# A change to a kernel

A Trainium2 kernel in raw Bass. Each change is traced through the code before it is run; then its result is given, and at the end why.

## The inputs

From the reference program:

~~~python
D_MODEL = 1024
BATCH = 1
SEQ = 256
DEPTH = 2
HG_HEADS = 4
HG_DK = 128
HG_DV = 128
HG_F = HG_HEADS * HG_DK
HG_V = HG_HEADS * HG_DV
HG_CHUNK = 64
SB_HEADS = 8
SB_DH = 64
SB_W = SB_HEADS * SB_DH
SB_BLOCK = 128
PEER_HEADS = 8
PEER_NKEYS = 128
PEER_N = PEER_NKEYS * PEER_NKEYS
PEER_DKEY = 128
PEER_TOPK = 16
PEER_TOK_BLOCK = 16
DN_ALPHA = (2.0 * DEPTH) ** 0.25
DN_BETA = (8.0 * DEPTH) ** -0.25
LN_EPS = 1e-5
RMS_EPS = 1e-6
IN_SIZES = (HG_F, HG_F, HG_V, HG_V, SB_W, SB_W, SB_W, D_MODEL, D_MODEL)
IN_WIDTH = sum(IN_SIZES)
IN_SPLITS = tuple(int(s) for s in np.cumsum(IN_SIZES)[:-1])
GRID_W = 64
CTX_LEN = 256
N_MIXERS = 2
N_HEADS = 16
N_KV_HEADS = 4
HEAD_DIM = D_MODEL // N_HEADS
GROUP = N_HEADS // N_KV_HEADS
Q_DIM = N_HEADS * HEAD_DIM
KV_DIM = N_KV_HEADS * HEAD_DIM
WINDOW = 128
BLOCK = 128
ROPE_THETA = 10000.0
ROPE_QUARTER = HEAD_DIM // 4
CONV_WIDTH = 3
D_FF = 2816
N_MOD = 9
NEG_INF = -1e30
HALF_STEP = 0.5
_drawn_inputs = setup_inputs
def setup_inputs(seed=0):
    out = dict(first_inputs(seed))
    for name, value in second_inputs(seed + 1).items():
        if name != "x":
            out[name + "_2"] = value
    return out
def setup_inputs(seed=0):
    import zlib
    import numpy as np
    out = dict(_drawn_inputs(seed))
    spreads = {}
    factors = {'b_ada': 4.563, 'lb_logits': 8.0, 'hg_norm_g': 32.316, 'attn_sink_2': 8.0}
    for name, (base, spread) in spreads.items():
        noise = np.random.default_rng([zlib.crc32(name.encode()), seed]).standard_normal(out[name].shape)
        drawn = base * np.exp(spread * noise) if base else spread * noise
        out[name] = jnp.asarray(drawn.astype(out[name].dtype))
    for name, factor in factors.items():
        out[name] = (out[name] * factor).astype(out[name].dtype)
    return out
~~~

## The kernel

This version passes the check below. Parts that the changes do not touch are left out, as marked.

~~~python
import math
from contextlib import ExitStack
import numpy as np
import concourse.bass as bass
from concourse import mybir
F32 = mybir.dt.float32
U32 = mybir.dt.uint32
F32R = mybir.dt.float32r
ALU = mybir.AluOpType
ACT = mybir.ActivationFunctionType
AX_X = mybir.AxisListType.X
P = 128
D = 1024
KC = D // P
SEQ = 256
TT = SEQ // P
DEPTH = 2
DN_ALPHA = (2.0 * DEPTH) ** 0.25
# ... lines 19 to 22 left out
SB_DH = 64
PEER_HEADS = 8
TOPK = 16
# ... lines 26 to 28 left out
D_FF = 2816
FC = D_FF // P
HD = 64
# ... lines 32 to 34 left out
QUARTERS = 4
# ... lines 36 to 45 left out
        self.sem = sem
        self.base = 0
    def at(self, k):
        return self.base + k
# ... lines 50 to 52 left out
    def tick(self, ins):
        ins.then_inc(self.count.sem, 1)
        self.n += 1
        self.count.base = self.n
    def wait(self):
        self.eng.wait_ge(self.count.sem, self.n)
    def link(self, ins):
        self.tick(ins)
        self.wait()
# ... lines 62 to 84 left out
        self.name, self.n, self.each, self.cols, self.last = name, n, chunks, cols, last
        self.source, self.split, self.first, self.index = source, split, first, index
# ... lines 87 to 99 left out
    def add(self, name, n, chunks, cols, source, split=True, last=None):
        assert n >= 2
        first = sum(g.n for g in self.groups)
# ... lines 103 to 107 left out
    def end(self):
        self.now += 1
    def group(self, after=0):
        at = self.now + after
# ... lines 112 to 124 left out
        at = g.starts(t, 2 * half)
# ... lines 126 to 140 left out
        left = n - f - 2
        done = f + 2
# ... lines 143 to 162 left out
    def split_hi(self, act, tile, quarters=range(QUARTERS)):
        if tile is None:
            return
        g, t, parity, turn = tile
# ... lines 167 to 173 left out
    def split_lo(self, dve, tile, quarters=range(QUARTERS)):
        if tile is None:
            return
        g, t, parity, _ = tile
# ... lines 178 to 186 left out
        parity, at = g.place(j, turn)
# ... lines 188 to 203 left out
        first, step = cols.start // 512, cols.step // 512
# ... lines 205 to 212 left out
DOWN_TILES = 6
def down_tiles(w):
    def source(t, c0, c1):
        unit, at = 2 * t + c0 // 4, c0 % 4
# ... lines 217 to 222 left out
def _build(nc, ctx, a, out):
    def sb(name, shape, dt=F32):
        return ctx.enter_context(nc.sbuf_tensor(name, shape, dt))
    def signal(name):
        return Signal(ctx.enter_context(nc.semaphore(name)))
# ... lines 228 to 230 left out
    x_tok = sb("x_tok", [P, TT, D])
    z_tok = sb("z_tok", [P, TT, D])
    y_tok = sb("y_tok", [P, TT, D])
    hT_hi = sb("hT_hi", [P, KC, SEQ], F32R)
    hT_lo = sb("hT_lo", [P, KC, SEQ], F32R)
    hT = (hT_hi, hT_lo)
    ident = sb("ident", [P, P])
    tri = sb("tri", [P, P])
    before = sb("before", [P, P])
# ... lines 240 to 246 left out
    adacol = sb("adacol", [P, DEPTH, 48])
    modcol = sb("modcol", [P, DEPTH, 72, 2])
    scol = sb("scol", [P, KC])
    bcol = sb("bcol", [P, KC])
    lbcol = sb("lbcol", [P, DEPTH, 2, HG_HEADS])
    stat = sb("stat", [P, 64])
    eps = sb("eps", [P, 1])
    ln_eps = sb("ln_eps", [P, 1])
    rows = sb("rows", [P, 3, D])
    context_kT = sb("context_kT", [P, 4, SEQ])
    context_v = sb("context_v", [P, TT, NKV * HD])
    ps = ctx.enter_context(nc.psum_tensor("ps", [P, 4, 1024], F32))
    arena, parts, side = None, None, None
# ... lines 260 to 262 left out
    def begin_parts(name, size, dt=F32R, side_size=0):
# ... lines 264 to 266 left out
        if side_size:
            side = inner.enter_context(nc.sbuf_tensor(f"side_{name}", [P, side_size], F32))
        parts = None
        if size:
            parts = inner.enter_context(nc.sbuf_tensor(f"parts_{name}", [P, size], dt))
    def begin_stretch(name, arena_size, parts_size, side_size=0):
# ... lines 273 to 275 left out
        arena = outer.enter_context(nc.sbuf_tensor(f"arena_{name}", [P, arena_size], F32))
# ... lines 277 to 279 left out
        at, out_ = 0, []
# ... lines 281 to 296 left out
    vec_step = signal("vec_step")
    act_step = signal("act_step")
    loaded = signal("loaded")
# ... lines 300 to 302 left out
    vec_ready = signal("vec_ready")
    act_ready = signal("act_ready")
    cols_ready = signal("cols_ready")
    halves_landed = [ctx.enter_context(nc.semaphore(f"half_landed_{k}")) for k in range(4)]
    GR = 8
    row_landed = [signal(f"rows_landed_{s}") for s in range(GR)]
    row_used = signal("row_used")
    turned = signal("turned")
# ... lines 311 to 329 left out
    expd = signal("exponentials_made")
    normalised = signal("normalised")
# ... lines 332 to 338 stand in the diff
    hidden_made = signal("hidden_made")
    merged = signal("merged")
    merged_rounded = signal("merged_rounded")
    merged_split = signal("merged_split")
    ln_variance = signal("ln_variance_made")
    ln_rooted = signal("ln_rooted")
    x_renewed = signal("x_renewed")
# ... lines 346 to 356 left out
    x_rooted = signal("x_rooted")
    x_normed = signal("x_normed")
    pair_turned = signal("pair_turned")
    pair_modulated = signal("pair_modulated")
    pair_split = signal("pair_split")
    gate_columns_made = signal("gate_columns_made")
    gate_row_made = signal("gate_row_made")
    gate_row_kept = signal("gate_row_kept")
# ... lines 365 to 367 left out
    weights = WeightStream(raw, w_hi, w_lo, halves_landed, hi_made, lo_made, used, whole_used)
# ... lines 369 to 402 left out
        at = MOD_BESIDE * l
# ... lines 404 to 424 left out
    V_BMOD = 0
    V_LB, V_HGG = 0, 8
    V_NG, V_CW = 16, 112
    V_LNG, V_LNB = 80, 72
# ... lines 429 to 461 left out
        def _(pe):
            pe.wait_ge(loaded.sem, loaded.base)
            for g, n in enumerate(group_rows):
                pe.transpose(ps[:, 0, g * P:g * P + n], vrows[0:n, g, :], ident[0:n, 0:n]) \
                    .then_inc(pe_done.sem, 1)
        @block.scalar
        def _(act):
            act.wait_ge(vec_ready.sem, vec_ready.at(1))
            for k, at in enumerate((V_C, V_C2, V_CCTX)):
                ins = act.activation(cond[:, :, k], vcol[:, 0, at:at + 8], ACT.Silu)
            ins.then_inc(act_ready.sem, 1)
# ... lines 473 to 499 left out
        def _(act):
            s = Steps(act, act_step)
            s.link(act.activation(lbcol[:, 1, 0, :], lbcol[:, 1, 0, :], ACT.Sigmoid, scale=-1.0))
        @block.vector
        def _(dve):
            dve.wait_ge(act_step.sem, act_step.base)
            for l in range(DEPTH):
                dve.tensor_scalar(lbcol[:, l, 1, :], lbcol[:, l, 0, :], -1.0, 1.0,
                                  ALU.mult, ALU.add)
# ... lines 509 to 523 left out
    def project_features(pe, t, bank, x_parts, j=None, turn=None, arrive=None):
        g = weights.group()
        last = sum(g.each) - 1
        if j is None:
            j, turn = t % 2, t // 2
        for start, n, parts in weights.sections(pe, t, j, turn):
# ... lines 530 to 539 left out
        for start, n, parts in weights.sections(pe, t, t % 2, t // 2):
# ... lines 541 to 549 left out
        last = sum(g.each) - 1
        for start, n, parts in weights.sections(pe, t, t % 2, t // 2):
# ... lines 552 to 584 left out
        dst, bias = adacol[:, l, :], vcol[:, 0, V_BADA + 48 * l:V_BADA + 48 * (l + 1)]
        row = arena[:, 0:1024].rearrange("k (u n) -> k u n", u=2)
        weights.begin(f"ada{l}")
        ahead = weights.first_tile(weights.group(1))
        with nc.Block(no_gpsimd_drain=True) as block:
            @block.sync
            def _(sp):
                weights.feed(sp)
# ... lines 593 to 633 left out
    def modulated_features(src, scale, shift, full, gain=None):
        normed = y_tok
# ... lines 636 to 694 left out
    def context_norm(scale, shift, gain, full, experts, heads):
        normed = y_tok
        with nc.Block(no_gpsimd_drain=True) as block:
# ... lines 698 to 725 left out
            def _(dve):
# ... lines 727 to 731 left out
                dve.reciprocal(stat[:, 4:6], stat[:, 2:4]).then_inc(vec_ready.sem, 1)
# ... lines 733 to 739 left out
    def broadcast_row(pe, column, unit):
        for c in range(KC):
            mm = pe.matmul(ps[:, unit, c * P:(c + 1) * P], column(c).to_broadcast([P, P]), ident[:],
                           start=True, stop=True)
        return mm
    def input_projection(l, qa, sg, km, ia, ga, qb, kb, vb, B, cleared):
# ... lines 746 to 749 left out
        with nc.Block(no_gpsimd_drain=True) as block:
            @block.sync
            def _(sp):
                weights.feed(sp)
# ... lines 754 to 762 left out
            def _(act):
                for t in range(n):
                    split_ahead(act=act, tile=(t, t % 2, t // 2))
                    if t == 1:
                        product_wait(act, t)
                        act.activation(sg.rearrange("p h t -> p (h t)"), ps[:, t % 2, :], ACT.Sigmoid)
                        act.activation(km.rearrange("p h t -> p (h t)"), ps[:, t % 2, :],
                                       ACT.Sigmoid, scale=-1.0).then_inc(unit_free[t % 2].sem, 1)
# ... lines 771 to 780 left out
            def _(dve):
                def scale_gates():
# ... lines 783 to 785 left out
                                          ALU.mult)
                    for h in range(HG_HEADS):
# ... lines 788 to 793 stand in the diff
                    split_ahead(dve=dve, tile=(t, t % 2, t // 2))
                    if t == 1:
# ... lines 796 to 824 left out
            def _(sp):
                weights.feed(sp)
            @block.tensor
            def _(pe):
                for t in range(4):
                    unit_wait(pe, t % 2, t // 2)
                    project_features(pe, t, blocks_of(t % 2), hT)
# ... lines 832 to 839 left out
            def _(dve):
                for t in range(4):
                    split_ahead(dve=dve, tile=(t, t % 2, t // 2))
# ... lines 843 to 912 left out
        def end(self):
            for signal_ in (sb_scored, sb_logged, sb_lost, sb_summed, sb_left, sb_weighed, sb_valued,
                            sb_kept):
                signal_.base += self.GROUPS
# ... lines 917 to 920 left out
        ahead = weights.first_tile(weights.group(1))
        with nc.Block(no_gpsimd_drain=True) as block:
            @block.sync
            def _(sp):
                beside.feed(sp)
# ... lines 926 to 1118 left out
        def _(sp):
            load_rows(sp, l, 0)
            weights.feed(sp)
# ... lines 1122 to 1178 left out
        gain, offset = ln_cols(V_LNG, 1, l, 0), ln_cols(V_LNB, 2, l, 0)
        normed = y_tok
        @block.sync
        def _(sp):
            weights.feed(sp)
# ... lines 1184 to 1282 left out
    def ln_cols(at, group, l, k):
        first = at + (2 * l + k) * KC
        return vcol[:, group, first:first + KC]
# ... lines 1286 to 1405 left out
        def end_phase(self):
            self.first += self.tiles
            for signal_ in (mod_rows, mod_turned, mod_copied):
                signal_.base += self.tiles
            if self.first == weights.group().n:
                weights.end()
# ... lines 1412 to 1443 left out
    def peer_select(l, sc, best, bestf, cand, pos, p12, eq, sel, index, gate):
# ... lines 1445 to 1461 left out
        pairs = weights.group().n // 2
        tiles, mod_tensor, mod_scalar = modulation_programs(
            l, rows[:, 0, :].rearrange("k (u n) -> k u n", u=2))
        with nc.Block(no_gpsimd_drain=True) as block:
            @block.sync
            def _(sp):
                weights.feed(sp)
            @block.tensor
            def _(pe):
                mod_tensor(pe)
            @block.scalar
            def _(act):
                for t in range(TT):
                    mod_scalar(act, t * (pairs // 2), pairs if t else pairs // 2)
                    act.wait_ge(vec_ready.sem, vec_ready.at(t + 1))
                    act.activation(gate[:, t], gate[:, t], ACT.Exp).then_inc(act_ready.sem, 1)
            @block.vector
            def _(dve):
                v = Steps(dve, vec_step)
                for t in range(TT):
# ... lines 1482 to 1500 left out
                    v.wait()
# ... lines 1502 to 1528 left out
                    dve.tensor_tensor(top, top, m, ALU.subtract).then_inc(vec_ready.sem, 1)
# ... lines 1530 to 1536 left out
                dst, bias = modcol[:, l, 72 - 4 * tiles:], vcol[:, 1 + l, V_BMOD + 72 - 4 * tiles:V_BMOD + 72]
# ... lines 1538 to 1543 left out
        mod_turned.base += tiles
        weights.end()
    HEADS = 2 * TT * PEER_HEADS
# ... lines 1547 to 1557 stand in the diff
            self.helped = HEADS // 2 if l else HEADS - 5
# ... lines 1559 to 1567 stand in the diff
            end = HEADS * TOPK
            upto = min(end, (self.done + heads) * TOPK + GR)
            at = self.fetched
            half_way = end // 2
            for slot in range(at, upto):
                left = slot - GR
                if left < 0:
                    gp.wait_ge(row_used.sem, row_used.at(slot + 1))
                elif self.by_tensor(left):
                    gp.wait_ge(row_summed.sem, row_summed.at(self.tensor_before(left) + 1))
                else:
                    gp.wait_ge(row_used.sem, row_used.at(GR + self.vector_before(left) + 1))
                k = slot % half_way
                gp.indirect_dma_start(
                    self.grow[:, slot % GR, :], None, self.tables[slot // half_way],
                    bass.IndirectOffsetOnAxis(ap=self.index[:, k:k + 1], axis=0)) \
                  .then_inc(row_landed[slot % GR].sem, 16)
            self.fetched = upto
        def enter_tile(self, dve, q):
            up, t = q // (HEADS // 2), q // PEER_HEADS % TT
            dve.wait_ge(row_used.sem, row_used.at(GR + self.vector_before(q * TOPK)))
# ... lines 1589 to 1612 stand in the diff
                        + row_landed[k % GR].at(16 * (q * TOPK // GR + k // GR + 1)))
        def use(self, dve, head, first, last, turn=0):
            q = self.done + head
            up = q // (HEADS // 2)
            each = TOPK - SHARED if q >= self.helped else TOPK
# ... lines 1618 to 1622 left out
            if first == 0 and up:
                dve.wait_ge(row_used.sem, turn * each + row_used.at(GR + self.vector_before(q * TOPK)))
                dve.tensor_copy(self.cell, self.acts[:, at]).then_inc(dots_kept.sem, 1)
                dve.wait_ge(dots_kept.sem, turn + dots_kept.at(q + 2))
            for k in range(first, last):
                slot = q * TOPK + k
# ... lines 1629 to 1632 left out
                if up:
                    dve.wait_ge(row_used.sem,
                                turn * each + row_used.at(GR + self.vector_before(slot)))
                    dve.scalar_tensor_tensor(out=self.tile, in0=row, scalar=cell,
                                             in1=self.tile, op0=ALU.mult, op1=ALU.add) \
                       .then_inc(row_used.sem, 1)
                else:
                    dve.tensor_tensor_reduce(row, row, self.tile, 1.0, 0.0,
                                             ALU.mult, ALU.add, cell).then_inc(row_used.sem, 1)
            if last == TOPK and not up:
                dve.wait_ge(row_used.sem, turn * TOPK + row_used.at(GR + (q + 1) * TOPK))
                dve.tensor_copy(self.acts[:, at], self.cell).then_inc(dots_kept.sem, 1)
        def end_phase(self, heads):
            self.done += heads
        def shared_cells(self, act, q, turn):
            at = bass.ds(turn * TOPK + q % (HEADS // 2) * TOPK, TOPK)
            before = self.tensor_before(q * TOPK)
            if before or not isinstance(turn, int):
                act.wait_ge(row_summed.sem, turn * SHARED + row_summed.at(before))
# ... lines 1652 to 1665 stand in the diff
                    cols = slice(half * 512, (half + 1) * 512)
                    mm = pe.matmul(ps[:, t, cols], self.diagonals[:, r, :],
                                   self.grow[:, k % GR, cols], start=opens and r == 0, stop=True,
                                   skip_group_check=True)
                mm.then_inc(row_summed.sem, 1)
        def alone(self, heads):
            pieces = []
            head = 0
            while head < heads:
# ... lines 1675 to 1681 stand in the diff
                def _(dve):
                    for head, n in pieces:
                        if (self.done + head) % PEER_HEADS == 0:
# ... lines 1685 to 1707 stand in the diff
            with nc.Block(no_gpsimd_drain=True) as block:
                @block.scalar
                def _(act):
                    act.activation(self.acts, self.acts, ACT.Gelu).then_inc(act_ready.sem, 1)
                @block.vector
                def _(dve):
                    v = Steps(dve, vec_step)
                    dve.wait_ge(act_ready.sem, act_ready.at(1))
                    v.link(dve.tensor_tensor(self.acts, self.acts,
                                             self.gate.rearrange("p t h k -> p (t h k)"), ALU.mult))
            act_ready.base += 1
        def end(self):
            assert self.done == HEADS
            row_used.base += self.vector_before(HEADS * TOPK)
            row_summed.base += self.tensor_before(HEADS * TOPK)
# ... lines 1723 to 1729 stand in the diff
        if experts is not None:
# ... lines 1731 to 1765 stand in the diff
            @block.sync
            def _(sp):
                weights.feed(sp)
            fetching(block, experts, heads)
            @block.tensor
            def _(pe):
                def tile(t, j, turn):
                    unit_wait(pe, j, turn)
                    project_features(pe, t, blocks_of(j), h, j, turn)
                in_pairs(11, pe, tile)
# ... lines 1776 to 1798 left out
    def token_gate_up(block, name, hff, silu, prod, entry):
        weights.begin(f"gu_{name}")
        @block.sync
        def _(sp):
            weights.feed(sp)
# ... lines 1804 to 1843 left out
    def gate_columns(dve, gate, gain, weight):
        dve.scalar_tensor_tensor(out=bcol[:], in0=gate, scalar=weight, in1=gain,
                                 op0=ALU.mult, op1=ALU.mult).then_inc(gate_columns_made.sem, 1)
# ... lines 1847 to 1855 left out
        normed = y_tok
# ... lines 1857 to 1941 left out
    def load_root_table(act):
        act.activation(stat[:, 60:61], eps[:], ACT.Sqrt)
# ... lines 1944 to 1962 left out
        cols = slice(g * width, (g + 1) * width)
# ... lines 1964 to 1984 left out
        parts = [h.rearrange("p (c t) -> p c t", t=SEQ) for h in hff]
        with nc.Block(no_gpsimd_drain=True) as block:
            @block.sync
            def _(sp):
                weights.feed(sp)
# ... lines 1990 to 2005 left out
            def _(dve):
                gate_columns(dve, *row)
                for t in range(DOWN_TILES):
                    if t // 2 < heads:
                        experts.use(dve, t // 2, 8 * (t % 2), 8 * (t % 2) + 8)
# ... lines 2011 to 2019 left out
        parts = [h.rearrange("p (c t) -> p c t", t=SEQ) for h in hff]
        last = DOWN_TILES - 1
        made = hidden_made.base - 11
        @block.sync
        def _(sp):
            weights.feed(sp)
        @block.tensor
        def _(pe):
            for t in range(DOWN_TILES):
                if t < 3:
                    pe.wait_ge(hidden_made.sem, made + min(11, 4 * t + 4))
                project_down(pe, t, parts, 2)
# ... lines 2032 to 2059 left out
            def _(sp):
                weights.feed(sp)
            fetching(block, experts, heads)
            @block.tensor
            def _(pe):
                gate_row(pe)
                for t in range(2):
                    unit_wait(pe, t, 0)
                    project_tokens(pe, t, tiles_of(t), h)
            @block.scalar
            def _(act):
                for t in range(2):
                    split_ahead(act=act, tile=(t, t, 0))
                    copy_tile(act, t)
                    squares(act, t, 512)
            @block.vector
            def _(dve):
                gate_columns(dve, *row)
                for t in range(2):
                    split_ahead(dve=dve, tile=(t, t, 0))
                    experts.use(dve, 0, 8 * t, 8 * t + 8)
# ... lines 2081 to 2085 left out
    def token_out(block, name, h, ready=None):
        weights.begin(name)
        @block.sync
        def _(sp):
            weights.feed(sp)
        @block.tensor
        def _(pe):
            for t in range(2):
                project_tokens(pe, t, tiles_of(2 + t), h, arrive=None if t else ready)
        @block.scalar
        def _(act):
            load_root_table(act)
            for t in range(2):
                split_ahead(act=act, tile=(t, t, 0), quarters=range(HI_EARLY if t else QUARTERS))
                product_wait(act, t)
                keep_squares(act, 2 + t, t, 512)
        @block.vector
        def _(dve):
            for t in range(2):
                split_ahead(dve=dve, tile=(t, t, 0), quarters=range(LO_EARLY if t else QUARTERS))
                product_wait(dve, t)
                keep_gated(dve, 2 + t, t, 512)
# ... lines 2108 to 2110 left out
    def context_add(parts_y, experts, heads):
        with nc.Block(no_gpsimd_drain=True) as block:
            fetching(block, experts, heads)
            @block.scalar
            def _(act):
                act.wait_ge(vec_ready.sem, vec_ready.at(1))
                act.activation(stat[:, 2:4], stat[:, 0:2], ACT.Sqrt, bias=eps[:], scale=1.0 / D) \
                   .then_inc(act_ready.sem, 1)
            @block.vector
            def _(dve):
                v = Steps(dve, vec_step)
                sums = stat[:, 32:40].rearrange("p (t g) -> p t g", g=4)[:, :, 0:parts_y]
                dve.tensor_reduce(stat[:, 0:2], sums, AX_X, ALU.add).then_inc(vec_ready.sem, 1)
# ... lines 2124 to 2138 left out
            def _(act):
                root_of_sums(act)
            @block.vector
            def _(dve):
                sum_squares(dve, parts_y)
                add_scaled(dve, Steps(dve, vec_step))
# ... lines 2145 to 2152 left out
    def mod_cols(l, k, s):
        return modcol[:, l, k * KC:(k + 1) * KC, s]
    def gain_cols(l, k):
        at = V_NG + (l * 6 + k) * KC
        return vcol[:, 3, at:at + KC]
# ... lines 2158 to 2160 left out
    def enter(parts_y, l, k, gain, weight):
        (full,) = carve((KC, SEQ))
        return token_norm(parts_y, mod_cols(l, k + 1, 0), lambda c: modcol[:, l, k * KC + c, 0:1],
                          gain_cols(l, gain), full,
                          (mod_cols(l, k + 2, 0), gain_cols(l, gain + 1), weight))
    def ffn(name, parts_y, l, k, gain):
        begin_stretch(f"ffn_{name}", 2048, 2 * D_FF * TT)
# ... lines 2168 to 2174 stand in the diff
        h, hff = carve((KC, SEQ), (D_FF * TT,), of=parts)
        silu = rows[:, 0, :].rearrange("p (u n) -> p u n", u=2)
        context_norm_in(l, k, gain, h, experts, heads[0])
        gate_up(name, (h,), (hff,), silu, experts, heads[1])
        down(name, (hff,), experts, heads[2], (mod_cols(l, k + 2, 1), gain_cols(l, gain + 1), 0.5))
# ... lines 2180 to 2183 left out
        at = V_CW + k * KC + c
# ... lines 2185 to 2189 left out
            def _(sp):
                weights.feed(sp)
            fetching(block, experts, heads)
            @block.tensor
            def _(pe):
                for t in range(6):
                    unit_wait(pe, t % 2, t // 2)
                    project_features(pe, t, blocks_of(t % 2), h)
# ... lines 2198 to 2244 left out
        pieces = (slice(0, 4), slice(4, 6), slice(6, 8))
        FIRST = 4
        @block.sync
        def _(sp):
            weights.feed(sp)
        arrive, row_kept = entry(block)
        @block.tensor
        def _(pe):
            for t in range(6):
                unit_wait(pe, t % 2, t // 2)
                if t == 1:
                    row_kept(pe)
                project_features(pe, t, blocks_of(t % 2), hT, arrive=None if t else arrive)
# ... lines 2258 to 2363 left out
    def rotate(dve, v, t, heads, out_, src, cos, sin, tmp, halves=(0, 1)):
# ... lines 2365 to 2380 left out
            def _(sp):
                weights.feed(sp)
# ... lines 2383 to 2394 left out
            def _(act):
                for t in range(2):
                    split_ahead(act=act, tile=(t, t, 0))
# ... lines 2398 to 2511 left out
    def window_attention(block, qkT, rot, rotate_late, kzT, vx, vz, s, pT, band, sink, less_sink):
        STAGES = NQ
        first_tile = weights.first_tile(weights.group())
        late = ps[:, 3, 512:1024]
# ... lines 2516 to 2613 left out
        def _(dve):
# ... lines 2615 to 2626 left out
            def normalise(k):
# ... lines 2628 to 2635 left out
            def keep_sums(k):
# ... lines 2637 to 2639 left out
                src = ps[:, 3, pair % 2 * 512:(pair % 2 + 1) * 512]
                v.link(dve.tensor_copy(hi, src))
                dve.tensor_tensor(lo, src, hi.bitcast(F32), ALU.subtract) \
                   .then_inc(cols_ready.sem, 1)
# ... lines 2644 to 2668 left out
        def ready(pe, pair):
            pe.wait_ge(cols_ready.sem, features + pair + 1)
        return ready
    ada_modulation(0)
    for l in range(DEPTH):
        begin_stretch(f"layer{l}", 11264, 4096, 1024)
        (qa, sg, km, ia, ga, qb, kb, vb, work) = carve(
# ... lines 2676 to 2683 stand in the diff
        o = y_tok[:, 0, :].rearrange("p (t n) -> p t n", t=TT)
        weights.begin(f"beside{l}")
        at = 4 * ADA_FIRST
# ... lines 2687 to 2694 left out
        Y, L, S = [ap[:, 0:2 * StickBreaking.WIDTH].rearrange("p (n w) -> p n w", n=2)
                   for ap in (sg.rearrange("p h t -> p (h t)"), y_tok[:, 0, :], y_tok[:, 1, :])]
# ... lines 2697 to 2699 left out
        _, gates = carve((4096,), (2 * KC, SEQ))
        gate_projection(l, gates)
        hf_tok, index, gate, small, rest = carve((TT, D), (TT, PEER_HEADS, TOPK),
# ... lines 2703 to 2725 left out
        experts = Experts(l, hf_tok, flat_index, gate, grow, acts, small)
# ... lines 2727 to 2730 left out
        else:
            context_ffn("z10", 1, 0, 0, experts, (1, 5, 3, 1))
            h, kz = carve((KC, SEQ), (TT, 2 * NKV, HD), of=parts)
            context_norm_in(1, 3, 2, h, experts, 1)
# ... lines 2735 to 2744 stand in the diff
    begin_stretch("attention", 14592, 0)
    entry = enter(left, 1, 3, 2, 1.0)
    scores, qk, rot, vx, qkT, cos, sin, tmp, band, sink, less_sink, pT = carve(
# ... lines 2748 to 2819 left out
~~~

## The check

Each version is built for the chip and then run in the instruction-level simulator with its race detector on. The run must end, and the outputs must be finite and agree with the reference within bounds. A version can fail by a data race, a semaphore race, a deadlock, NaN or inf, wrong values, a read of memory that it has not written, or a refusal by the build. The simulator fills memory that was never written with NaN and refuses most reads of bytes that still belong to an earlier tile.

## Change 1, to the kernel above

~~~diff
--- before.py
+++ after.py
@@ -332,7 +332,7 @@
     summed = signal("summed")
     dots_kept = signal("dots_kept")
     cells_kept = signal("cells_kept")
-    sum_kept = signal("sum_kept")
+    gate_used = signal("gate_row_used")
     diagonal_made = signal("diagonal_made")
     row_summed = signal("row_summed_by_tensor")
     tile_in_psum = signal("tile_in_psum")
@@ -788,6 +788,8 @@
                         ins = dve.tensor_scalar(sg[:, h, :], sg[:, h, :], lbcol[:, l, 1, h:h + 1],
                                                 lbcol[:, l, 0, h:h + 1], ALU.mult, ALU.add)
                     ins.then_inc(forget_scaled.sem, 1)
+                if l:
+                    renew(dve, Steps(dve, vec_step), 1)
                 for ap in cleared:
                     dve.memset(ap, 0.0)
                 for t in range(n):
@@ -1547,11 +1549,14 @@
     EXPERT_UNIT = 2
     SHARE = 4
     SHARED = TOPK // SHARE
+    SHARED_AT = 1
     class Experts:
         def __init__(self, l, hf_tok, index, gate, grow, acts, small):
             self.hf_tok, self.index, self.gate, self.grow, self.acts = hf_tok, index, gate, grow, acts
             self.y = hf_tok
             self.tile = ps[:, EXPERT_UNIT, :]
+            self.own_last = l > 0
+            self.last_tile = ps[:, EXPERT_UNIT + 1, :] if self.own_last else self.tile
             self.tables = [a[name].rearrange("l n d -> (l n) d") for name in ("peer_u", "peer_v")]
             self.cell = small[:, 32:48]
             self.done, self.fetched = 0, 0
@@ -1559,9 +1564,9 @@
             self.cells = small[:, 48:64]
             self.diagonals = parts[:, 0:SHARED * P].rearrange("p (r n) -> p r n", r=SHARED)
         def by_tensor(self, slot):
-            return slot // TOPK >= self.helped and slot % SHARE == SHARE - 1
+            return slot // TOPK >= self.helped and slot % SHARE == SHARED_AT
         def tensor_before(self, slot):
-            return max(0, slot - self.helped * TOPK) // SHARE
+            return max(0, slot - self.helped * TOPK + SHARE - 1 - SHARED_AT) // SHARE
         def vector_before(self, slot):
             return slot - self.tensor_before(slot)
         def fetch(self, gp, heads):
@@ -1589,24 +1594,18 @@
             n = q // PEER_HEADS
             if not up:
                 ins = dve.tensor_copy(self.tile, self.hf_tok[:, t, :])
+            elif t and self.own_last:
+                dve.wait_ge(gate_row_kept.sem, gate_row_kept.at(1))
+                self.tile = self.last_tile
+                ins = dve.memset(self.tile, 0.0)
             else:
                 if t:
-                    self.keep_sum(dve, t - 1, q)
+                    dve.tensor_copy(self.y[:, t - 1, :], self.tile).then_inc(tile_in_psum.sem, 1)
                     dve.wait_ge(tile_in_psum.sem, tile_in_psum.at(n + 1))
                     n += 1
                 ins = dve.memset(self.tile, 0.0)
             ins.then_inc(tile_in_psum.sem, 1)
             dve.wait_ge(tile_in_psum.sem, tile_in_psum.at(n + 1))
-        def keep_sum(self, dve, t, q):
-            if q > self.helped:
-                dve.wait_ge(row_summed.sem, row_summed.at(self.tensor_before(q * TOPK)))
-                dve.tensor_copy(self.y[:, t, :], self.tile).then_inc(sum_kept.sem, 1)
-                sum_kept.base += 1
-                dve.wait_ge(sum_kept.sem, sum_kept.at(0))
-                ins = dve.tensor_tensor(self.y[:, t, :], self.y[:, t, :], ps[:, t, :], ALU.add)
-            else:
-                ins = dve.tensor_copy(self.y[:, t, :], self.tile)
-            ins.then_inc(tile_in_psum.sem, 1)
         def landed(self, eng, q, k, turn):
             eng.wait_ge(row_landed[k % GR].sem,
                         turn * (16 * TOPK // GR)
@@ -1652,14 +1651,13 @@
             act.copy(self.cells, self.acts[:, at]).then_inc(cells_kept.sem, 1)
             act.wait_ge(cells_kept.sem, turn + cells_kept.at(q - self.helped + 1))
             for r in range(SHARED):
-                k = r * SHARE + SHARE - 1
+                k = r * SHARE + SHARED_AT
                 act.activation(self.diagonals[:, r, :], ident[:], ACT.Copy,
                                scale=self.cells[:, k:k + 1]).then_inc(diagonal_made.sem, 1)
-        def shared_rows(self, pe, q, turn):
-            opens = isinstance(turn, int)
+        def shared_rows(self, pe, q, turn, opens):
             t, before = q // PEER_HEADS % TT, self.tensor_before(q * TOPK)
             for r in range(SHARED):
-                k = r * SHARE + SHARE - 1
+                k = r * SHARE + SHARED_AT
                 pe.wait_ge(diagonal_made.sem, turn * SHARED + diagonal_made.at(before + r + 1))
                 self.landed(pe, q, k, turn)
                 for half in range(2):
@@ -1675,7 +1673,6 @@
                 n = min(heads - head, PEER_HEADS - (self.done + head) % PEER_HEADS)
                 pieces.append((head, n))
                 head += n
-            helped = self.done >= self.helped
             with nc.Block(no_gpsimd_drain=True) as block:
                 fetching(block, self, heads)
                 @block.vector
@@ -1685,23 +1682,6 @@
                             self.enter_tile(dve, self.done + head)
                         with dve.Fori(0, n) as i:
                             self.use(dve, head, 0, TOPK, i)
-                    if helped:
-                        dve.wait_ge(row_used.sem,
-                                    row_used.at(GR + self.vector_before(HEADS * TOPK)))
-                        self.keep_sum(dve, TT - 1, HEADS)
-                if helped:
-                    @block.scalar
-                    def _(act):
-                        for head, n in pieces:
-                            self.shared_cells(act, self.done + head, 0)
-                            with act.Fori(1, n) as i:
-                                self.shared_cells(act, self.done + head, i)
-                    @block.tensor
-                    def _(pe):
-                        for head, n in pieces:
-                            self.shared_rows(pe, self.done + head, 0)
-                            with pe.Fori(1, n) as i:
-                                self.shared_rows(pe, self.done + head, i)
             self.end_phase(heads)
         def weigh(self):
             assert self.done == HEADS // 2
@@ -1723,7 +1703,7 @@
             diagonal_made.base += self.tensor_before(HEADS * TOPK)
             cells_kept.base += HEADS - self.helped
             dots_kept.base += HEADS
-            tile_in_psum.base += HEADS // PEER_HEADS + TT
+            tile_in_psum.base += HEADS // PEER_HEADS + (0 if self.own_last else 1)
             for s_ in range(GR):
                 row_landed[s_].base += 16 * HEADS * TOPK // GR
     def fetching(block, experts, heads):
@@ -1731,35 +1711,242 @@
             @block.gpsimd
             def _(gp):
                 experts.fetch(gp, heads)
-    def peer_end(l, y):
+    def renew(dve, v, t):
+        v.link(dve.tensor_tensor(x_tok[:, t, :], y_tok[:, t, :], rows[:, 1, :], ALU.mult))
+        v.link(dve.tensor_tensor(x_tok[:, t, :], x_tok[:, t, :], rows[:, 2, :], ALU.add))
+    def close_layer(l, experts):
+        last = l == DEPTH - 1
+        first, heads = experts.done, HEADS - experts.done
+        late = max(first, HEADS - PEER_HEADS)
+        looped = late - first
+        normed = y_tok
+        modulated = parts[:, 2048:4096].rearrange("p (c t) -> p c t", t=SEQ)
         ahead = weights.first_tile(weights.group())
+        turn_unit = (0, 2 if last else 3)
+        pairs = KC // 2
+        summed_at, normed_at, turned_at, split_at = (24, 26, 28, 29) if last else (27, 28, 29, 30)
+        if last:
+            scale, shift = mod_cols(0, 1, 0), lambda c: modcol[:, 0, c, 0:1]
+        else:
+            scale, shift = adacol[:, 1, 8:16], lambda c: bcol[:, c:c + 1]
         with nc.Block(no_gpsimd_drain=True) as block:
+            fetching(block, experts, heads)
             @block.sync
             def _(sp):
                 load_rows(sp, l, 1)
             @block.tensor
             def _(pe):
                 broadcast_row(pe, lambda c: adacol[:, l, 40 + c:41 + c], 3).then_inc(pe_done.sem, 1)
+                if looped:
+                    experts.shared_rows(pe, first, 0, True)
+                    with pe.Fori(1, looped) as i:
+                        experts.shared_rows(pe, first, i, False)
+                for q in range(late, HEADS):
+                    experts.shared_rows(pe, q, 0, q == late)
+                    if q == turned_at:
+                        pe.wait_ge(x_normed.sem, x_normed.at(1))
+                        for c in range(KC):
+                            mm = pe.transpose(ps[:, turn_unit[0], c * P:(c + 1) * P],
+                                              normed[:, 0, c * P:(c + 1) * P], ident[:])
+                        mm.then_inc(turned.sem, 1)
+                    if last and q == HEADS - 2:
+                        pe.wait_ge(gate_columns_made.sem, gate_columns_made.at(1))
+                        pe.wait_ge(act_ready.sem, act_ready.at(1))
+                        broadcast_row(pe, lambda c: bcol[:, c:c + 1], 0).then_inc(gate_row_made.sem, 1)
+                for pair in range(pairs):
+                    if pair % 2 == 0:
+                        pe.wait_ge(x_normed.sem, x_normed.at(2 + pair // 2))
+                    for c in (2 * pair, 2 * pair + 1):
+                        mm = pe.transpose(ps[:, turn_unit[1], c * P:(c + 1) * P],
+                                          normed[:, 1, c * P:(c + 1) * P], ident[:])
+                    mm.then_inc(pair_turned.sem, 1)
             @block.scalar
             def _(act):
+                s_ = Steps(act, act_step)
+                def root_of_variance(t):
+                    act.wait_ge(ln_variance.sem, ln_variance.at(t + 1))
+                    act.activation(stat[:, 4 + t:5 + t], stat[:, 2 * t + 1:2 * t + 2], ACT.Sqrt,
+                                   bias=ln_eps[:]).then_inc(ln_rooted.sem, 1)
+                def root_of_squares(t):
+                    act.wait_ge(x_renewed.sem, x_renewed.at(t + 1))
+                    s_.link(act.activation(modulated[:, :, t * P:(t + 1) * P],
+                                           x_tok[:, t, :].rearrange("p (c n) -> p c n", n=P),
+                                           ACT.Square, accum_out=stat[:, 40 + t:41 + t]))
+                    act.activation(stat[:, 42 + t:43 + t], stat[:, 40 + t:41 + t], ACT.Sqrt,
+                                   bias=eps[:], scale=1.0 / D).then_inc(x_rooted.sem, 1)
+                def modulate(t, c):
+                    return act.activation(modulated[:, c, t * P:(t + 1) * P],
+                                          ps[:, turn_unit[t], c * P:(c + 1) * P], ACT.Identity,
+                                          bias=shift(c), scale=scol[:, c:c + 1])
+                load_root_table(act)
                 act.wait_ge(pe_done.sem, pe_done.at(1))
-                act.copy(rows[:, 0, :], ps[:, 3, :]).then_inc(act_ready.sem, 1)
-                act.wait_ge(vec_ready.sem, vec_ready.at(1))
-                act.activation(stat[:, 6:8], stat[:, 4:6], ACT.Sqrt).then_inc(act_ready.sem, 1)
-                weights.split_hi(act, ahead)
+                act.copy(rows[:, 0, :], ps[:, 3, :]).then_inc(gate_row_kept.sem, 1)
+                if looped:
+                    experts.shared_cells(act, first, 0)
+                    with act.Fori(1, looped) as i:
+                        experts.shared_cells(act, first, i)
+                for q in range(late, HEADS):
+                    experts.shared_cells(act, q, 0)
+                    if q == late:
+                        weights.split_hi(act, ahead)
+                    if q == summed_at + 1:
+                        root_of_variance(0)
+                    if last and q == normed_at + 1:
+                        root_of_squares(0)
+                    if q == turned_at + 1:
+                        act.wait_ge(cols_ready.sem, cols_ready.at(1))
+                        act.wait_ge(turned.sem, turned.at(1))
+                        for c in range(KC):
+                            s_.tick(modulate(0, c))
+                        s_.wait()
+                        act.activation(hT_hi[:, :, 0:P], modulated[:, :, 0:P], ACT.Copy) \
+                           .then_inc(act_ready.sem, 1)
+                root_of_variance(1)
+                if last:
+                    act.wait_ge(gate_row_made.sem, gate_row_made.at(1))
+                    act.wait_ge(gate_used.sem, gate_used.at(1))
+                    act.copy(rows[:, 0, :], ps[:, 0, :])
+                    root_of_squares(1)
+                for pair in range(pairs):
+                    act.wait_ge(pair_turned.sem, pair_turned.at(pair + 1))
+                    modulate(1, 2 * pair)
+                    modulate(1, 2 * pair + 1).then_inc(pair_modulated.sem, 1)
             @block.vector
             def _(dve):
                 v = Steps(dve, vec_step)
-                dve.wait_ge(act_ready.sem, act_ready.at(1))
-                dve.wait_ge(loaded.sem, loaded.at(32))
-                pieces = [(t, k * 512, y[:, t, k * 512:(k + 1) * 512])
-                          for k in range(2) for t in range(TT)]
-                residual_norm(dve, 2, v, pieces, rows[:, 0, :], rows[:, 1, :], rows[:, 2, :])
-                weights.split_lo(dve, ahead)
+                def columns_in():
+                    if last:
+                        gate_columns(dve, mod_cols(0, 2, 0), gain_cols(0, 1), 0.5)
+                        dve.scalar_tensor_tensor(out=scol[:], in0=scale, scalar=1.0,
+                                                 in1=gain_cols(0, 0), op0=ALU.add, op1=ALU.mult) \
+                           .then_inc(cols_ready.sem, 1)
+                        return
+                    v.link(dve.scalar_tensor_tensor(out=bcol[:], in0=scale, scalar=1.0,
+                                                    in1=ln_cols(V_LNB, 2, l, 1),
+                                                    op0=ALU.add, op1=ALU.mult))
+                    v.link(dve.tensor_tensor(bcol[:], bcol[:], adacol[:, 1, 0:8], ALU.add))
+                    dve.scalar_tensor_tensor(out=scol[:], in0=scale, scalar=1.0,
+                                             in1=ln_cols(V_LNG, 1, l, 1),
+                                             op0=ALU.add, op1=ALU.mult).then_inc(cols_ready.sem, 1)
+                def scale_and_add(t, src):
+                    v.link(dve.tensor_tensor(y_tok[:, t, :], src, rows[:, 0, :], ALU.mult))
+                    v.link(dve.scalar_tensor_tensor(out=x_tok[:, t, :], in0=x_tok[:, t, :],
+                                                    scalar=DN_ALPHA, in1=y_tok[:, t, :],
+                                                    op0=ALU.mult, op1=ALU.add))
+                def variance(t):
+                    for k in range(2):
+                        at = 16 + 12 * t + 6 * k
+                        v.tick(dve.bn_stats(stat[:, at:at + 6], x_tok[:, t, k * 512:(k + 1) * 512]))
+                    v.wait()
+                    dve.bn_aggr(stat[:, 2 * t:2 * t + 2], stat[:, 16 + 12 * t:28 + 12 * t]) \
+                       .then_inc(ln_variance.sem, 1)
+                def parts_of(t):
+                    n = D // (1 + t)
+                    return [slice(k * n, (k + 1) * n) for k in range(1 + t)]
+                def normalise(t):
+                    dve.wait_ge(ln_rooted.sem, ln_rooted.at(t + 1))
+                    v.link(dve.reciprocal(stat[:, 8 + t:9 + t], stat[:, 4 + t:5 + t]))
+                    for cols in parts_of(0 if last else t):
+                        ins = dve.tensor_scalar(normed[:, t, cols], x_tok[:, t, cols],
+                                                stat[:, 2 * t:2 * t + 1], stat[:, 8 + t:9 + t],
+                                                ALU.subtract, ALU.mult)
+                        if last:
+                            v.link(ins)
+                        else:
+                            ins.then_inc(x_normed.sem, 1)
+                def normalise_again(t):
+                    dve.wait_ge(x_rooted.sem, x_rooted.at(t + 1))
+                    v.link(dve.reciprocal(stat[:, 44 + t:45 + t], stat[:, 42 + t:43 + t]))
+                    for cols in parts_of(t):
+                        dve.tensor_scalar(normed[:, t, cols], x_tok[:, t, cols],
+                                          stat[:, 44 + t:45 + t], None, ALU.mult) \
+                           .then_inc(x_normed.sem, 1)
+                def renew_and_tell(t):
+                    v.link(dve.tensor_tensor(x_tok[:, t, :], normed[:, t, :], rows[:, 1, :], ALU.mult))
+                    dve.tensor_tensor(x_tok[:, t, :], x_tok[:, t, :], rows[:, 2, :], ALU.add) \
+                       .then_inc(x_renewed.sem, 1)
+                columns_in()
+                if looped:
+                    experts.enter_tile(dve, first)
+                    with dve.Fori(0, looped) as i:
+                        experts.use(dve, 0, 0, TOPK, i)
+                for q in range(late, HEADS):
+                    experts.use(dve, q - first, 0, TOPK)
+                    if q == summed_at:
+                        dve.wait_ge(gate_row_kept.sem, gate_row_kept.at(1))
+                        if last:
+                            dve.wait_ge(row_summed.sem,
+                                        row_summed.at(experts.tensor_before(late * TOPK)))
+                            scale_and_add(0, ps[:, 0, :])
+                            v.link(dve.tensor_tensor(y_tok[:, 0, :], ps[:, EXPERT_UNIT, :],
+                                                     rows[:, 0, :], ALU.mult))
+                            v.link(dve.tensor_tensor(x_tok[:, 0, :], x_tok[:, 0, :], y_tok[:, 0, :],
+                                                     ALU.add))
+                        else:
+                            scale_and_add(0, experts.y[:, 0, :])
+                        variance(0)
+                    if q == normed_at:
+                        normalise(0)
+                        if last:
+                            dve.wait_ge(loaded.sem, loaded.at(32))
+                            renew_and_tell(0)
+                        else:
+                            weights.split_lo(dve, ahead, (0,))
+                    if last and q == normed_at + 1:
+                        normalise_again(0)
+                    if q == turned_at:
+                        if last:
+                            weights.split_lo(dve, ahead, (0, 1))
+                        else:
+                            dve.wait_ge(loaded.sem, loaded.at(32))
+                            dve.wait_ge(x_normed.sem, x_normed.at(1))
+                            renew(dve, v, 0)
+                            weights.split_lo(dve, ahead, (1,))
+                    if q == split_at:
+                        dve.wait_ge(act_ready.sem, act_ready.at(1))
+                        dve.tensor_tensor(hT_lo[:, :, 0:P], modulated[:, :, 0:P],
+                                          hT_hi[:, :, 0:P].bitcast(F32), ALU.subtract)
+                        weights.split_lo(dve, ahead, (2,))
+                dve.wait_ge(row_summed.sem, row_summed.at(experts.tensor_before(HEADS * TOPK)))
+                scale_and_add(1, ps[:, 1, :])
+                dve.wait_ge(row_used.sem, row_used.at(GR + experts.vector_before(HEADS * TOPK)))
+                dve.tensor_tensor(y_tok[:, 1, :], experts.last_tile, rows[:, 0, :], ALU.mult) \
+                   .then_inc(gate_used.sem, 1)
+                dve.wait_ge(gate_used.sem, gate_used.at(1))
+                v.link(dve.tensor_tensor(x_tok[:, 1, :], x_tok[:, 1, :], y_tok[:, 1, :], ALU.add))
+                variance(1)
+                normalise(1)
+                if last:
+                    renew_and_tell(1)
+                    normalise_again(1)
+                weights.split_lo(dve, ahead, (3,))
+                for pair in range(pairs):
+                    dve.wait_ge(pair_modulated.sem, pair_modulated.at(pair + 1))
+                    at = slice(2 * pair, 2 * pair + 2)
+                    v.link(dve.tensor_copy(hT_hi[:, at, P:SEQ], modulated[:, at, P:SEQ]))
+                    dve.tensor_tensor(hT_lo[:, at, P:SEQ], modulated[:, at, P:SEQ],
+                                      hT_hi[:, at, P:SEQ].bitcast(F32), ALU.subtract)
+        experts.end_phase(heads)
+        experts.end()
         loaded.base += 32
         pe_done.base += 1
-        act_ready.base += 2
-        vec_ready.base += 1
+        act_ready.base += 1
+        turned.base += 1
+        cols_ready.base += 1
+        gate_row_kept.base += 1
+        gate_used.base += 1
+        ln_variance.base += TT
+        ln_rooted.base += TT
+        x_normed.base += 1 + TT
+        pair_turned.base += pairs
+        pair_modulated.base += pairs
+        if last:
+            gate_columns_made.base += 1
+            gate_row_made.base += 1
+            x_renewed.base += TT
+            x_rooted.base += TT
+    def entered(block):
+        return None, lambda pe: None
     def gate_up(name, h, hff, silu, experts, heads):
         weights.begin(f"gu_{name}")
         with nc.Block(no_gpsimd_drain=True) as block:
@@ -2168,7 +2355,8 @@
         hff = carve((D_FF * TT,), (D_FF * TT,), of=parts)
         silu, prod = carve((2, 512), (2, 512))
         with nc.Block(no_gpsimd_drain=True) as block:
-            token_gate_up(block, name, hff, silu, prod, enter(parts_y, l, k, gain, 0.5))
+            entry = entered if parts_y is None else enter(parts_y, l, k, gain, 0.5)
+            token_gate_up(block, name, hff, silu, prod, entry)
             token_down(block, name, hff)
         return 2
     def context_ffn(name, l, k, gain, experts, heads):
@@ -2676,8 +2864,9 @@
             (4, SEQ), (4, SEQ), (4, SEQ), (TT, 512), (TT, 512), (4, SEQ), (4, SEQ), (TT, 512),
             (3072,))
         oa_hi, oa_lo, ob_hi, ob_lo = carve((4, SEQ), (4, SEQ), (4, SEQ), (4, SEQ), of=parts)
-        modulated_features(x_tok, adacol[:, l, 8:16], lambda c: adacol[:, l, c:c + 1],
-                           arena[:, 0:2048].rearrange("p (c t) -> p c t", t=SEQ))
+        if l == 0:
+            modulated_features(x_tok, adacol[:, l, 8:16], lambda c: adacol[:, l, c:c + 1],
+                               arena[:, 0:2048].rearrange("p (c t) -> p c t", t=SEQ))
         ke, scores, cross = work[:, 0:1024], work[:, 1024:2048], work[:, 2048:2560]
         input_projection(l, qa, sg, km, ia, ga, qb, kb, vb, rows[:, 0, :], (rows[:, 2, :], ke, scores))
         oaT, obT = (oa_hi, oa_lo), (ob_hi, ob_lo)
@@ -2735,10 +2924,8 @@
             context_keys(h, kz, context_v[:], context_kT[:], experts, 1)
             experts.alone(HEADS // 2 - experts.done)
             experts.weigh()
-        experts.alone(HEADS - experts.done)
-        experts.end()
-        peer_end(l, hf_tok)
-    left = ffn("x00", 0, 0, 0, 0)
+        close_layer(l, experts)
+    left = ffn("x00", None, 0, 0, 0)
     left = conv(left)
     left = ffn("x01", left, 0, 6, 4)
     left = ffn("x10", left, 1, 0, 0)
~~~

### Trace

1. Hunks in order.
- `sum_kept` becomes `gate_used`.
- `input_projection`: for `l=1`, `renew(...,1)` reads `y_tok[:,1]`, `rows[:,1:3]` and writes `x_tok[:,1]`.
- `SHARED_AT = 1`; `own_last`; `last_tile` is `ps[:,3]` for `l=1`, else `ps[:,2]`.
- `by_tensor` and `tensor_before` move to slots with `slot % 4 == 1`.
- `enter_tile`: new branch on `gate_row_kept`; `keep_sum` removed.
- `shared_cells`, `shared_rows`: new `k`; `opens` is an argument.
- `alone`: helped ScalarE and TensorE programs removed.
- `end`: `tile_in_psum` count.
- `peer_end` becomes `close_layer`: PSUM units 0 to 3, `modulated = parts[:, 2048:4096]`, `stat`, `scol`, `bcol`, `hT`, `rows`, many signals.
- `ffn`: `entered`; `modulated_features` only for `l == 0`; new call sites.

2. Constants. `HEADS = 32`. For `l=1`: `helped = 16`, `first = 16`, `late = 24`, `looped = 8`. For `l=0`: `helped = 27`. The calls that set `done` are left out; `summed_at = 27` fits `first = late = 27`, `looped = 0`. `ps` is `[P, 4, 1024]` fp32, so one unit is 4 KiB, two banks: columns 0..511 and 512..1023.

3. Is `tensor_before` right? With `d = slot - helped*16` it is `(d+2)//4`: d=0→0, 1→0, 2→1, 5→1, 6→2, 16→4. That counts earlier slots with remainder 1. For d=-1, `1//4 = 0`. It agrees with `by_tensor` and with `k = 1, 5, 9, 13`. The line of `use` that skips tensor slots is left out.

4. `tile_in_psum`. `l=1`: entries at q=0, 8, 16 give 3; at q=24 `n = 3`, the memset makes 4 and the wait is `at(4)`; `end` adds 4+0. `l=0`: at q=24 the copy makes 4, the memset 5; `end` adds 4+1. Both totals match. `close_layer` calls `enter_tile` only for `first`; the entry at q=24 would lie in the left-out lines of `use`.

5. The removed block took with it the `row_used`, `row_summed` and `sum_kept` waits before the final sum. New code: `dve.wait_ge(row_summed.sem, ...tensor_before(HEADS * TOPK))` precedes the read of `ps[:,1,:]`, and `dve.wait_ge(row_used.sem, ...)` precedes the read of `last_tile`. For tile 0 of the last layer, `row_summed.at(tensor_before(late * TOPK))` = 32 precedes `scale_and_add(0, ps[:, 0, :])`. Replaced in full.

6. Accumulation. `start=opens and r == 0` fires for both halves at q=16 (unit 0) and q=24 (unit 1) for `l=1`, and at q=27 (unit 1) for `l=0`. Later transposes and broadcasts go to units 0, 2 and 3, never unit 1, so the open group keeps its written-bits.

7. Deadlock in the last layer? ScalarE after q=25 waits `ln_variance.at(1)`, sent by VectorE after `use(24)`. `use(24)` needs fetches whose `left` reaches slot 24·16+7, hence only TensorE rows up to q=24, whose diagonals are already made. ScalarE at q=27 waits `x_renewed`, sent after `use(26)`. TensorE at q=28 waits `x_normed.at(1)`, sent after `use(27)`. ScalarE at q=29 waits `turned`; VectorE at q=29 waits `act_ready`. Every wait points to an earlier head. For `l=0` the chain is 27, 28, 29, 30 and also points backwards. `x_normed` gets 1+2 = 3 increments, equal to `1 + TT`. No cycle appears.

8. Reuse of whole units.
- Unit 3: TensorE writes the gate row, ScalarE copies it after `pe_done`. The `l=1` memset waits `gate_row_kept.at(1)`. The `l=0` transposes wait `x_normed.at(2)`, which VectorE sends after its own `gate_row_kept` wait.
- Unit 0, last layer: the linked read in `scale_and_add(0, ...)` precedes `x_normed.at(1)`. ScalarE reads only after `turned`, attached to the eighth transpose. The broadcast at q=30 waits `act_ready.at(1)`, sent after `s_.wait()` on all eight `modulate(0, c)`.
- Unit 2, last layer: its read at q=24 is linked, long before `x_normed.at(2)`.
- `rows[:,0,:]` is overwritten only after `gate_used.at(1)`.
These are ordered.

9. The tile-1 transposes. TensorE runs
`if pair % 2 == 0: pe.wait_ge(x_normed.sem, x_normed.at(2 + pair // 2))`, then
`pe.transpose(ps[:, turn_unit[1], c * P:(c + 1) * P], ...)` for `c` in `2*pair, 2*pair+1`, then `mm.then_inc(pair_turned.sem, 1)`.
ScalarE runs `act.wait_ge(pair_turned.sem, pair_turned.at(pair + 1))` and `modulate(1, 2 * pair)`, which reads `ps[:, turn_unit[t], c * P:(c + 1) * P]`.
By hand for `l=0`, unit 3 (banks 6 and 7):
- pair 0: columns 0..255, bank 6
- pair 1: columns 256..511, bank 6
- pair 2: columns 512..767, bank 7
- pair 3: columns 768..1023, bank 7
Does anything keep ScalarE's read of pair 0 apart from TensorE's write of pair 1? ScalarE is released at `pair_turned` = 1. TensorE has no wait before pair 1, since `1 % 2 != 0`. It never waits on `pair_modulated`; only VectorE does. ScalarE does not wait for count 2 before its first read. So a ScalarE read of bank 6, columns 0..127, and a TensorE write of bank 6, columns 256..511, all 128 partitions, have no ordering either way. Pairs 2 and 3 repeat this in bank 7, and the last layer repeats it in unit 2. The Trainium skill, "PSUM — Partial Sum Buffer", states that two engines on one bank and quadrant collide even on disjoint columns, and that guards go by bank, not by address. The suspicion stands: an unordered bank conflict in the first `close_layer`.

10. Same-engine neighbours. `renew` links both instructions, so its read of `rows[:,2,:]` completes before the `memset` of `cleared`. `renew(dve, v, 0)` overwrites `x_tok[:,0]` after `x_normed.at(1)`. `bn_aggr` output `stat[:, 2t]` is read after `ln_rooted`. The `Square` writes into `modulated` are linked before `modulate`. `normalise_again` rewrites `normed` after the linked multiply in `renew_and_tell`. `stat` ranges 0..5, 8..9, 16..39, 40..45 and 60 are disjoint. `scol` and `bcol` are read after `cols_ready.at(1)`; the `bcol` writes before it are linked. Each of these has its wait.

11. Operands. No VectorE instruction takes two PSUM tensor inputs, and GpSimd touches no PSUM. Each `modulated` column range is written by `modulate` before it is read (`s_.wait()`, `act_ready`, `pair_modulated`). The dtype and size of `parts` at this point are set in left-out lines; `begin_parts` defaults to `F32R`, and `modulated` carries no bitcast. Whether that costs precision in `hT_lo` cannot be decided from the printed lines, and a value error would show only at the end of the run.

12. Weighing. Counts, accumulation flags and wait chains close in steps 3 to 8 and 10. The fault of step 9 depends on no unseen line: the missing order exists on every schedule, and it is reached at the end of layer 0's `close_layer`, before any output is compared. The `parts` dtype question of step 11 ranks below it as possible only. The forecast is a PSUM bank conflict between ScalarE's `modulate(1, 0)` and TensorE's pair-1 transposes, reported as a data race.

Verdict before the run: it fails with a data race (chance of passing: 27 in 100).

### Result

The version failed with a data race.

~~~text
PsumBankConflict: PSUM bank conflict (core 0): Activation READ(ps) and the earlier PE WRITE(ps) both use PSUM bank 6, partitions 0-31, and nothing orders them: the earlier instruction is PE instruction #3280 and engine Activation is only synchronized with PE instructions through #3278.
Prior Instruction I-8795 :  PE Matmult out=[dt.float32@ps_set+3456:[[4096, 128], [1, 128]]] in=[dt.float32@ident_set:[[128, 128], [1, 128]], dt.float32@y_tok_set+1408:[[2048, 128], [1, 128]]] start_tensor_calc=True stop_tensor_calc=True is_transpose=True tile_size=(128, 128) tile_position=(0, 0)  update:S[pair_turned]++1
Current Instruction I-8867 : ACT Activation wait:S[pair_turned]>=5 out=[dt.float32@parts_context_0_set+2176:[[7680, 128], [1, 128]]] in=[dt.float32@ps_set+3072:[[4096, 128], [1, 128]], dt.float32@bcol_set:[[8, 128], [1, 1]], dt.float32@scol_set:[[8, 128], [1, 1]], 0] func=ActivationFunctionType.Identity 
~~~

## Trying a fix

Step 9 found it. PE #3280 (I-8795, `ps_set+3456`, `c` = 3) ends pair 1; I-8867 reads `ps_set+3072`, `c` = 0. Its wait `pair_turned>=5` is `at(1)` over base 4 and covers only #3278, with bank 6 shared. ScalarE needs each bank's even count.

~~~diff
--- before.py
+++ after.py
@@ -1809,5 +1809,5 @@
                     root_of_squares(1)
                 for pair in range(pairs):
-                    act.wait_ge(pair_turned.sem, pair_turned.at(pair + 1))
+                    act.wait_ge(pair_turned.sem, pair_turned.at(2 * (pair // 2) + 2))
                     modulate(1, 2 * pair)
                     modulate(1, 2 * pair + 1).then_inc(pair_modulated.sem, 1)
~~~

The waits become 2, 2, 4, 4, so each bank's four transposes end before ScalarE reads it, in unit 3 and in the last layer's unit 2. TensorE waits on nothing new and still posts four increments, so no cycle or count changes. The message prints `modulated` as float32, which eases the doubt of step 11. The remaining risk is a fault later in layer 1, whose longer `close_layer` and late `renew` this run never reached. Chance of passing: 82 in 100.

The patched version passed the check.

The pass confirms that waiting for the counts 2, 2, 4, 4 ends the report and that no later fault of this check follows in layer 1; the patched version was not run on a chip. The patch cures the fault. It gives up the overlap of reading pair 0 or 2 with writing pair 1 or 3. A TensorE wait on `pair_modulated` before each odd pair would also order them.

## Why change 1 failed

The rule is from the Trainium skill's "PSUM — Partial Sum Buffer": two engines may not touch one bank and quadrant unordered, even on disjoint columns. Before the change, `peer_end` had TensorE write one whole row to unit 3, and ScalarE read it only after `pe_done`.

A chip would be harmed whenever the two accesses overlap: that page gives status 1004 and wrong reads (not run here).

The trace in hindsight. Step 9 decided it, with the right cause, unit and bank. The repeats in bank 7 and unit 2 were not run in the failing form.

Step 7 is false in "Every wait points to an earlier head": VectorE's `act_ready` wait at `split_at` is met by ScalarE at `turned_at + 1`, the same head (29 in the last layer, 30 in layer 0). Two more waits of that chain are met at the same head: the `x_rooted` wait of `normalise_again(0)` (head 27, last layer) and the `ln_rooted` wait of `normalise(0)` in layer 0 (head 28). No cycle follows, and the patched version ends with those waits.

Step 11's doubt is settled for layer 0: the message prints `dt.float32@parts_context_0_set`, and the patched version keeps `modulated` unchanged. Step 10's "the `bcol` writes before it are linked" holds for layer 0 only: in the last layer `gate_columns` increments `gate_columns_made` with no link, and TensorE waits on that before it reads `bcol`. Steps 2, 3, 4 and 11 rested on left-out lines (`first = 27`, parts of `use`, `parts`).

To carry over. When TensorE fills a PSUM region in pieces and another engine is released piece by piece, map each piece to its 2 KiB bank (512 fp32 columns). Check that no later piece lands in a bank and 32-partition quadrant being read unless a wait orders the two.
